# Forward pass of a three-layer hybrid attention network over 256 tokens

A Trainium2 kernel in Tile, and a series of changes to it. Each change is traced through the code, then its result is given.

The kernel runs 256 tokens through stages such as `gla`, `ffn`, `nsa`, `mix2` and `peer`, with the residual in `self.x` and the normalised, transposed operand in the pair `self.xh`, `self.xl`. Weight units arrive by DMA into `raw`, are split by the scalar and vector engines into `whi` and `wlo`, and are multiplied on the tensor engine in three products by `mm3`, accumulating in eight shared `ps` tiles. Side work is written as Python generators in `self.bg`, which `tick` advances one step at a time between units and `drain` runs to the end. In `nsa`, `second()` turns the `mix1` norm into `xh` and `xl` while the `kv_a` units run, and `heads` and `comp` are interleaved with the later queries. The framework derives the waits between conflicting accesses to a tile from the order in which the code issues them, so the order of generator steps decides which write a read sees.

## The inputs

The reference program's inputs, by name, type and shape:

~~~text
x: float32 [1, 256, 1024]
norm_mix: float32 [2, 1024]
norm_ffn: float32 [2, 1024]
gla_w_in: float32 [1, 1024, 3088]
gla_w_alpha_up: float32 [1, 16, 512]
gla_b_alpha: float32 [1, 512]
gla_norm: float32 [1, 4, 256]
gla_w_o: float32 [1, 1024, 1024]
kv_norm: float32 [1024]
nsa_w_kv: float32 [1024, 1536]
cmp_pe_k: float32 [32, 64]
cmp_pe_v: float32 [32, 64]
cmp_k_w1: float32 [2048, 256]
cmp_k_w2: float32 [256, 64]
cmp_v_w1: float32 [2048, 256]
cmp_v_w2: float32 [256, 64]
nsa_w_in: float32 [1, 1024, 1072]
nsa_w_o: float32 [1, 1024, 1024]
ffn_w_up: float32 [2, 1024, 5632]
ffn_conv_w: float32 [2, 3, 5632]
ffn_conv_b: float32 [2, 5632]
ffn_w_down: float32 [2, 2816, 1024]
norm_final: float32 [1024]
meta_tokens_2: float32 [16, 1024]
norm_mix_2: float32 [1, 1024]
w_in_2: float32 [1, 1024, 3600]
conv_qk_2: float32 [1, 4, 1024]
b_igate_2: float32 [1, 4]
b_fgate_m_2: float32 [1, 4]
m_out_norm_2: float32 [1, 512]
b_fgate_f_2: float32 [1, 8]
f_q_norm_2: float32 [1, 64]
f_k_norm_2: float32 [1, 64]
w_out_2: float32 [1, 1024, 1024]
norm_ffn_2: float32 [1, 1024]
peer_query_2: float32 [1, 1024, 2048]
peer_sub_keys_2: float32 [1, 8, 2, 128, 128]
peer_u_2: float32 [1, 16384, 1024]
peer_v_2: float32 [1, 16384, 1024]
~~~

## The kernel

This version passes the check below. Parts that the changes do not touch are left out, as marked.

~~~python
from contextlib import ExitStack
import concourse.bass as bass
import concourse.tile as tile
from concourse import mybir
F32 = mybir.dt.float32
F32R = mybir.dt.float32r
BF = mybir.dt.bfloat16
I32 = mybir.dt.int32
U32 = mybir.dt.uint32
AF = mybir.ActivationFunctionType
ALU = mybir.AluOpType
AX = mybir.AxisListType.X
PSUM = bass.MemoryType.PSUM
D = 1024
KT = 8
T = 256
NMETA = 16
L2 = T + NMETA
FF = 2816
NF = FF // 128
EPS = 1e-6
NEG = -1e30
class Pack:
    def __init__(self):
        self.parts, self.at, self.n = [], {}, 0
    def add(self, name, a):
        import numpy as np
        a = np.asarray(a, dtype=np.float32).reshape(128, -1)
        self.at[name] = (self.n, self.n + a.shape[1])
        self.n += a.shape[1]
        self.parts.append(a)
    def array(self):
        import numpy as np
        return np.ascontiguousarray(np.concatenate(self.parts, axis=1))
GAINS = ("mix0", "gla", "ffn0", "kv", "mix1", "ffn1", "fin", "mix2", "ffn2")
GLA_LEVELS = (64, 32, 16, 8, 4, 2, 1)
MASKED = (16, 8, 4, 2, 1)
def prep(inp):
# ... lines 39 to 41 left out
    def cols(v):
        return v.reshape(-1, 128).T
    def wunits(w):
        k, f = w.shape
        return np.ascontiguousarray(w.reshape(k // 128, 128, f // 128, 128).transpose(2, 1, 0, 3)).reshape(f // 128, 128, k)
    def tunits(w):
        k, f = w.shape
        return np.ascontiguousarray(w.reshape(k // 256, 2, 128, f // 512, 512).transpose(3, 0, 2, 1, 4)).reshape(f // 512 * (k // 256), 128, 1024)
    A = {}
# ... lines 51 to 64 left out
    PG = Pack()
# ... lines 66 to 83 left out
    PN = Pack()
# ... lines 85 to 87 left out
    PN.add("cos", np.tile(np.cos(ang), (4, 1)))
    PN.add("sin", np.tile(np.sin(ang), (4, 1)))
# ... lines 90 to 119 left out
    PM = Pack()
# ... lines 121 to 142 left out
class Net:
    RAW, SPL = 4, 4
    TT = ((0, 128), (128, 128))
    TM = ((0, NMETA), (NMETA, 128), (NMETA + 128, 128))
    def __init__(self, tc, A, at, stack):
        self.tc, self.nc, self.A, self.at = tc, tc.nc, A, at
        self.es = stack
        self.k = 0
        self.bg = []
        self.ctiles = {}
        self.right = None
# ... lines 154 to 156 left out
        self.pp = stack.enter_context(tc.tile_pool(name="ps", bufs=8, space=PSUM))
        self.ident = self.t(self.cp, [128, 128])
        self.neg = self.t(self.cp, [128, 8])
        self.nc.gpsimd.memset(self.ident, 0.0)
        self.nc.gpsimd.affine_select(self.ident, self.ident, pattern=[[-1, 128]], compare_op=ALU.not_equal, fill=1.0, base=0,
                                     channel_multiplier=1)
        self.nc.gpsimd.memset(self.neg, -0.5)
    def pool(self, name, stack=None, side=None):
        return (stack or self.es).enter_context(self.tc.tile_pool(name=name, bufs=1, side=side, reuse_waits="tile"))
    def t(self, pool, shape, dt=F32, tag=None, bufs=None):
        self.k += 1
        kw = {}
        if tag:
            kw["tag"] = tag
        if bufs:
            kw["bufs"] = bufs
        return pool.tile(shape, dt, name=f"{tag or 'v'}_{self.k}", **kw)
    def ps(self):
        self.k += 1
        return self.pp.tile([128, 512], F32, name=f"ps_{self.k}", tag="ps")
    def consts(self, name, pool):
        n = self.A[name].shape[1]
        t = self.t(pool, [128, n])
        self.nc.scalar.dma_start(t, self.A[name])
        self.ctiles[name] = t
    def cc(self, what, src="c0"):
        a, b = self.at[src][what]
        return self.ctiles[src][:, a:b]
    def tick(self, n=1):
        for _ in range(n):
            while self.bg:
                try:
                    next(self.bg[0])
                    break
                except StopIteration:
                    self.bg.pop(0)
    def drain(self):
        while self.bg:
            self.tick()
    def unit(self, ap):
        nc = self.nc
        raw = self.t(self.wp, [128, 1024], F32, tag="raw", bufs=self.RAW)
        nc.sync.dma_start(raw, ap)
        hi = self.t(self.wp, [128, 1024], F32R, tag="whi", bufs=self.SPL)
        nc.scalar.activation(hi, raw, AF.Copy)
        lo = self.t(self.wp, [128, 1024], F32R, tag="wlo", bufs=self.SPL)
        nc.vector.tensor_sub(lo, raw, hi.bitcast(F32))
        return hi, lo
    def split(self, hi, lo, src):
        self.nc.scalar.activation(hi, src, AF.Copy)
        self.nc.vector.tensor_sub(lo, src, hi.bitcast(F32))
    def mm3(self, o, lh, ll, rh, rl, first, last):
        nc = self.nc
        nc.tensor.matmul(o, lh, rh, start=first, stop=False)
        nc.tensor.matmul(o, lh, rl, start=False, stop=False)
        nc.tensor.matmul(o, ll, rh, start=False, stop=last)
    def unit_w(self, ap, xh, xl, n, o):
        hi, lo = self.unit(ap)
        for k in range(KT):
            s = slice(k * 128, (k + 1) * 128)
            self.mm3(o, hi[:, s], lo[:, s], xh[:, k, :n], xl[:, k, :n], k == 0, k == KT - 1)
    def gemm_w(self, units, xh, xl, n, evac, per=1, ticks=1):
        p = None
        for i in range(units.shape[0]):
            if i % per == 0:
                p = self.ps()
            self.unit_w(units[i], xh, xl, n, p[:, (i % per) * n:(i % per) * n + n])
            self.tick(ticks)
            if i % per == per - 1:
                evac(i // per, p)
    def gemm_t(self, units, xh, xl, tt, evac):
        for g in range(units.shape[0] // 4):
            ps = [self.ps() for _ in tt]
            for u in range(4):
                hi, lo = self.unit(units[4 * g + u])
                for j in range(2):
                    k = 2 * u + j
                    s = slice(512 * j, 512 * j + 512)
                    for o, (a, _) in zip(ps, tt):
                        a = slice(a, a + 128)
                        self.mm3(o, xh[:, k, a], xl[:, k, a], hi[:, s], lo[:, s], k == 0, k == KT - 1)
                self.tick()
            evac(g, ps)
    def root(self, pool, v, n, scale):
        r = self.t(pool, [128, n])
        self.nc.gpsimd.tensor_scalar(r, v, scale, EPS, op0=ALU.mult, op1=ALU.add)
        self.nc.gpsimd.tensor_tensor(r, r, self.neg[:, :n], op=ALU.pow)
        return r
    def rstd(self, pool, v, n, scale):
        nc = self.nc
        rows = v.shape[0]
        y = self.t(pool, [rows, n], tag=f"ny{n}", bufs=2)
        q = self.t(pool, [rows, n], tag=f"nq{n}", bufs=2)
        nc.vector.tensor_scalar(v, v, scale, EPS, op0=ALU.mult, op1=ALU.add)
        yi, vi = y.bitcast(I32), v.bitcast(I32)
        nc.vector.tensor_scalar(yi, vi, 1, None, op0=ALU.logical_shift_right)
# ... lines 253 to 258 left out
    def open_right(self, gains, extra=()):
        self.right = ExitStack()
        self.rp = self.pool(f"right{self.k}", self.right, "right")
        self.gains = {}
        for g in gains:
            t = self.gains[g] = self.t(self.rp, [128, D])
            i = GAINS.index(g)
            self.nc.scalar.dma_start(t, self.A["gains"][i:i + 1].to_broadcast([128, D]))
    def close_right(self):
        self.right.close()
    def xt(self, pool=None, n=T, tag="xt"):
        return [self.t(pool or self.ap, [128, KT, n], F32R, tag=tag + c, bufs=1) for c in "hl"]
    def turn_half(self, xn, hi, lo, k, at):
        p = self.ps()
        for j in range(4):
            self.nc.tensor.transpose(p[:, j * 128:(j + 1) * 128], xn[:, j * 128:(j + 1) * 128], self.ident)
        src = p.rearrange("p (k t) -> p k t", k=4)
        self.split(hi[:, k:k + 4, at:at + 128], lo[:, k:k + 4, at:at + 128], src)
    class Norm:
        def __init__(self, net, x, dests, at=0):
            self.n, self.x, self.dests, self.at = net, x, dests, at
            self.src = x
            self.ss = net.t(net.rp, [128, 4])
            self.xn = {}
        def half(self, t, g):
            return self.x[:, t, g * 512:(g + 1) * 512]
        def square(self, ss, t, g, x):
            sq = self.n.t(self.n.rp, [128, 512], BF, tag="sq", bufs=1)
            self.n.nc.vector.scalar_tensor_tensor(sq, x, 1.0 / D, x, op0=ALU.mult, op1=ALU.mult, accum_out=ss[:, 2 * t + g:2 * t + g + 1])
        def stat(self, t, g):
            self.square(self.ss, t, g, self.half(t, g))
        def pow(self, v):
            r = self.n.t(self.n.rp, [128, 1], tag="nr", bufs=4)
            self.n.nc.gpsimd.tensor_tensor(r, v, self.n.neg[:, 0:1], op=ALU.pow)
            return r
        def root(self, t):
            v = self.n.t(self.n.rp, [128, 1], tag="nv", bufs=4)
            self.n.nc.gpsimd.tensor_scalar(v, self.ss[:, 2 * t:2 * t + 1], self.ss[:, 2 * t + 1:2 * t + 2], EPS, op0=ALU.add, op1=ALU.add)
            return self.pow(v)
        def scale(self, t, i):
            for g in range(2):
                c = slice(g * 512, (g + 1) * 512)
                xn = self.xn[t, g, i] = self.n.t(self.n.rp, [128, 512], tag="xn", bufs=3)
                self.n.nc.vector.scalar_tensor_tensor(xn, self.src[:, t, c], self.rs[t], self.n.gains[self.dests[i][0]][:, c],
                                                      op0=ALU.mult, op1=ALU.mult)
        rs = {}
        def start(self, t):
            self.rs = {**self.rs, t: self.root(t)}
            self.scale(t, 0)
        def turn(self, t, g, i=0):
            _, hi, lo = self.dests[i]
            self.n.turn_half(self.xn[t, g, i], hi, lo, 4 * g, self.at + t * 128)
        def second(self):
            for t in range(2):
                self.scale(t, 1)
                yield
                for g in range(2):
                    self.turn(t, g, 1)
                    yield
    class Norm2(Norm):
        def __init__(self, net, x, dests, at):
            super().__init__(net, x, dests, at)
            self.s2 = net.t(net.rp, [128, 4])
            self.src = net.t(net.rp, [128, 2, D])
        def square(self, ss, t, g, x):
            sq = self.n.t(self.n.rp, [128, 512], BF, tag="sq", bufs=1)
            self.n.nc.scalar.activation(sq, x, AF.Square, scale=1.0 / 32.0, accum_out=ss[:, 2 * t + g:2 * t + g + 1])
        def stat(self, t, g):
            c = slice(g * 512, (g + 1) * 512)
            self.n.nc.vector.tensor_mul(self.src[:, t, c], self.half(t, g), self.n.gains["fin"][:, c])
            self.square(self.ss, t, g, self.half(t, g))
            self.square(self.s2, t, g, self.src[:, t, c])
        def root(self, t):
            nc = self.n.nc
            r = self.r = super().root(t)
            v = self.n.t(self.n.rp, [128, 1], tag="nv", bufs=4)
            nc.gpsimd.tensor_scalar(v, self.s2[:, 2 * t:2 * t + 1], self.s2[:, 2 * t + 1:2 * t + 2], r, op0=ALU.add, op1=ALU.mult)
            nc.gpsimd.tensor_scalar(v, v, r, EPS, op0=ALU.mult, op1=ALU.add)
            r2 = self.pow(v)
            nc.gpsimd.tensor_mul(r2, r2, r)
            return r2
        def start(self, t):
            super().start(t)
            self.n.nc.scalar.activation(self.x[:, t], self.src[:, t], AF.Copy, scale=self.r)
    def add_half(self, nrm, t, g, p):
        h = nrm.half(t, g)
        self.nc.vector.tensor_add(h, p, h)
        nrm.stat(t, g)
    class Residual:
        def __init__(self, net, units, xh, xl):
            self.n, self.units, self.xh, self.xl = net, units, xh, xl
            self.ps = None
            self.done = 0
        def prod(self, ps, t, u, un):
            hi, lo = un
            for j in range(2):
                k, s = 2 * u + j, slice(512 * j, 512 * j + 512)
                a = slice(t * 128, t * 128 + 128)
                self.n.mm3(ps[t], self.xh[:, k, a], self.xl[:, k, a], hi[:, s], lo[:, s], k == 0, k == KT - 1)
        def step(self):
            if not self.ps:
                self.ps = [self.n.ps() for _ in range(2)]
            un = self.n.unit(self.units[self.done])
            for t in range(2):
                self.prod(self.ps, t, self.done, un)
            self.done += 1
        def finish(self, nrm, fill=None):
            n = self.n
            while self.done < 4:
                self.step()
                n.tick()
            for t in range(2):
                n.add_half(nrm, t, 0, self.ps[t])
            ps = [n.ps() for _ in range(2)]
            un = []
            for u in range(4):
                un.append(n.unit(self.units[4 + u]))
                self.prod(ps, 0, u, un[u])
            n.add_half(nrm, 0, 1, ps[0])
# ... lines 378 to 387 left out
            nrm.turn(1, 1)
    def lead(self, units, xh, xl, tt):
        un = [self.unit(units[u]) for u in range(4)]
        ps = [self.ps() for _ in tt]
        def prod(i):
            a = slice(tt[i][0], tt[i][0] + 128)
            for u in range(4):
                for j in range(2):
                    k, s = 2 * u + j, slice(512 * j, 512 * j + 512)
                    self.mm3(ps[i], xh[:, k, a], xl[:, k, a], un[u][0][:, s], un[u][1][:, s], k == 0, k == KT - 1)
        for i in range(len(tt) - 1):
            prod(i)
        def rest():
            prod(len(tt) - 1)
            return ps
# ... lines 403 to 419 left out
    def gla(self):
        nc = self.nc
        with ExitStack() as es:
# ... lines 423 to 439 left out
            E = {}
# ... lines 441 to 443 left out
            def view(a, m):
                return a.rearrange("p (n u m) -> p n u m", u=2, m=m)
# ... lines 446 to 465 left out
            def decay(m):
                n = 512 // m
                e = E[m] = self.t(sp, [128, 1024])
                ev, bv = view(e, m), view(bf, m)
                r = bv[:, :, 0, m - 1:m].to_broadcast([128, n, m])
                nc.vector.tensor_sub(ev[:, :, 0], r, bv[:, :, 0])
                nc.vector.tensor_sub(ev[:, :, 1], bv[:, :, 1], r)
                nc.scalar.activation(e, e, AF.Exp, scale=1.0 / 16.0)
# ... lines 474 to 562 left out
            def evac_b(g, ps):
                for t in range(2):
                    s = slice((g % 2) * 512, (g % 2) * 512 + 512)
                    if g < 2:
                        nc.scalar.activation(v[:, t, s], ps[t], AF.Copy)
                    else:
                        nc.scalar.activation(rg[:, t, s], ps[t], AF.Silu)
# ... lines 570 to 577 left out
    def ffn(self, l, after, lead):
        nc = self.nc
        with ExitStack() as es:
# ... lines 581 to 583 left out
            cw = self.cc(f"conv{l}").rearrange("p (f u j) -> p f u j", u=2, j=4)
            def evac(i, p):
                if i == 0:
                    self.close_right()
                    nrm.append(after())
                u = self.t(sp, [128, 2, T], tag="u", bufs=3)
                for j in range(2):
                    w = cw[:, i, j]
                    o, s = u[:, j], p[:, j * T:(j + 1) * T]
                    nc.scalar.activation(o, s, AF.Identity, bias=w[:, 3:4], scale=w[:, 2:3])
                    nc.vector.scalar_tensor_tensor(o[:, 1:], s[:, :T - 1], w[:, 1:2], o[:, 1:], op0=ALU.mult, op1=ALU.add)
                    nc.vector.scalar_tensor_tensor(o[:, 2:], s[:, :T - 2], w[:, 0:1], o[:, 2:], op0=ALU.mult, op1=ALU.add)
                sg = self.t(sp, [128, T], tag="sg", bufs=3)
                nc.scalar.activation(sg, u[:, 0], AF.Silu)
                nc.vector.tensor_mul(sg, sg, u[:, 1])
                self.split(gh[:, i], gl[:, i], sg)
# ... lines 600 to 603 left out
            def prod(f, t, g):
                hi, lo = un[f]
                s, w = slice(t * 128, t * 128 + 128), slice(512 * g, 512 * g + 512)
                self.mm3(ps[t][g], gh[:, f, s], gl[:, f, s], hi[:, w], lo[:, w], f == 0, f == NF - 1)
            un = {}
            LAST = 4
# ... lines 610 to 616 left out
            for f in last:
                un[f] = self.unit(self.A[f"dn{l}"][f])
                prod(f, 0, 0)
            self.add_half(nrm, 0, 0, ps[0][0])
# ... lines 621 to 639 left out
    def before_nsa(self):
        self.open_right(["kv", "mix1"])
        self.kh, self.kl = self.xt(self.rp, tag="kt")
        return lambda: self.Norm(self, self.x, [("kv", self.kh, self.kl), ("mix1", self.xh, self.xl)])
    def nsa(self):
        nc = self.nc
        cn = lambda n: self.cc(n, "cn")
        with ExitStack() as es:
# ... lines 648 to 650 left out
            def load_w1(n, i):
                w = self.t(sp, [128, 4, 256], tag="w1", bufs=4)
                nc.sync.dma_start(w, self.A[f"cw1{n}"][:, 4 * i:4 * i + 4])
                w1.append(w)
            for i in range(4):
                load_w1("k", i)
            bcm = self.t(sp, [128, 128], BF)
            bid = self.t(sp, [128, 128], BF)
            nc.gpsimd.tensor_copy(bcm, cn("causal"))
            nc.gpsimd.tensor_copy(bid, self.ident)
            xh, xl, kh, kl = self.xh, self.xl, self.kh, self.kl
            kc = self.t(sp, [128, 2, 2, 16])
            vc = self.t(sp, [16, 256])
            vblk = self.t(sp, [128, 8, 2, 64])
            nc.gpsimd.memset(kc, 0.0)
            nc.gpsimd.memset(vc, 0.0)
            kT = self.t(sp, [128, 2, 2, T])
            qT = self.t(sp, [128, 8, T])
            qr = self.t(sp, [128, 8, T])
            vs = self.t(sp, [128, 2, 512])
            gt = self.t(sp, [128, 2, 48])
            pcT = self.t(sp, [128, 2, T])
            oh, ol = self.xt(sp)
            def rope(dst, raw):
                p = self.ps()
                nc.tensor.matmul(p, cn("rot"), raw.rearrange("p j t -> p (j t)"), start=True, stop=True)
                u = self.t(sp, [128, 2, T], tag="rp", bufs=1)
                nc.vector.tensor_mul(u, p.rearrange("p (j t) -> p j t", j=2), cn("sin")[:, None, :].to_broadcast([128, 2, T]))
                nc.gpsimd.tensor_mul(dst, raw, cn("cos")[:, None, :].to_broadcast([128, 2, T]))
                nc.vector.tensor_add(dst, dst, u)
            def rope_later(*a):
                yield
                rope(*a)
                yield
            xs = {}
            def spread(n, raw):
                yield
                xx = xs[n] = [self.t(sp, [128, 520]) for i in range(2)]
                nc.gpsimd.memset(xx[1][:, 512:], 0.0)
                for e in range(2):
                    p = self.ps()
                    nc.tensor.matmul(p, cn(f"dup{e}"), raw.rearrange("p j t -> p (j t)"), start=True, stop=True)
                    src = p.rearrange("p (j b s u) -> p j b s u", j=2, b=16, u=2)
                    for par in range(2):
                        r = slice(64 * par, 64 * par + 64)
                        for i in range(2):
                            nc.vector.tensor_add(xx[i][:, :512].rearrange("p (j e b s) -> p j e b s", j=2, e=2, s=8)[r, :, e],
                                                 src[r, :, :, :, par],
                                                 cn(f"pe{n}")[r, 8 * i:8 * i + 8][:, None, None, :].to_broadcast([64, 2, 16, 8]))
                yield
            def compress(n):
                xx = xs[n]
                ph = self.ps()
                for jj in range(16):
                    i = jj // 8
                    nc.tensor.matmul(ph[:64, :256], xx[i].rearrange("p (n s) -> p n s", s=8)[:, i:i + 64, jj % 8], w1[0][:, jj % 4],
                                     start=jj == 0, stop=jj == 15)
                    if jj % 4 == 3:
                        w1.pop(0)
                        if n == "k":
                            load_w1("v", jj // 4)
                        yield
                ge = self.t(sp, [64, 256], tag="ge", bufs=1)
                nc.scalar.activation(ge, ph[:64, :256], AF.Gelu_apprx_tanh)
                yield
                p = self.ps()
                for u in range(2):
                    nc.tensor.transpose(p[:, u * 64:u * 64 + 64], ge[:, u * 128:(u + 1) * 128], self.ident[:64, :64])
                gT = self.t(sp, [128, 2, 64], tag="geT", bufs=1)
                nc.vector.tensor_copy(gT.rearrange("p u n -> p (u n)"), p[:, :128])
                yield
                p = self.ps()
                if n == "k":
                    for u in range(2):
                        nc.tensor.matmul(p[:, :64], cn("w2k")[:, u * 128:(u + 1) * 128], gT[:, u], start=u == 0, stop=u == 1)
                    for par in range(2):
                        r = slice(64 * par, 64 * par + 64)
                        nc.vector.tensor_copy(kc[r, :, par, :15], p[r, :64].rearrange("p (j u n) -> p j u n", j=2, u=2)[:, :, par, :15])
                    yield
                    return
                for h in range(4):
                    for u in range(2):
                        nc.tensor.matmul(p[:15, h * 64:(h + 1) * 64], gT[:, u, h * 16:h * 16 + 15], cn("w2v")[:, u * 64:(u + 1) * 64],
                                         start=u == 0, stop=u == 1)
                nc.vector.tensor_copy(vc[:15], p[:15, :256])
                yield
                p = self.ps()
                nc.tensor.matmul(p[:, :256], cn("rep")[:16], vc, start=True, stop=True)
                for j in range(2):
                    nc.vector.tensor_mul(vblk[:, 4 * j:4 * j + 4],
                                         p[:, j * 128:(j + 1) * 128].rearrange("p (u d) -> p u d", u=2)[:, None].to_broadcast([128, 4, 2, 64]),
                                         cn("blk").rearrange("p (g u) -> p g u", u=2)[:, :, :, None].to_broadcast([128, 4, 2, 64]))
                yield
            later = []
            def evac_kv(i, p):
                raw = self.t(sp, [128, 2, T], tag="kraw", bufs=2)
                nc.scalar.activation(raw.rearrange("p j t -> p (j t)"), p, AF.Copy)
                self.bg.insert(0, spread("kv"[i], raw) if i < 2 else rope_later(kT[:, i - 2], raw))
                if i < 2:
                    self.bg.append(compress("kv"[i]))
            ps = self.rest()
            for t in range(2):
                nc.scalar.activation(vs[:, t], ps[t], AF.Copy)
            sec = self.nrm.second()
            self.bg.append(sec)
            self.gemm_w(self.A["kv_a"], kh, kl, T, evac_kv, per=2, ticks=2)
            for _ in sec:
                pass
            hi, lo = self.unit(self.A["nsa_q"][0])
            p = self.ps()
            for t in range(2):
                a = slice(t * 128, t * 128 + 128)
                for k in range(KT):
                    s = slice(k * 128, k * 128 + 48)
                    self.mm3(p[:, t * 48:(t + 1) * 48], xh[:, k, a], xl[:, k, a], hi[:, s], lo[:, s], k == 0, k == KT - 1)
            gf = gt.rearrange("p t c -> p (t c)")
            nc.scalar.activation(gf, p[:, :96], AF.Exp, scale=-1.0)
            nc.vector.tensor_scalar(gf, gf, 1.0, None, op0=ALU.add)
            nc.vector.reciprocal(gf, gf)
            def comp(j):
                pc = [self.ps() for _ in range(2)]
                ct = self.t(sp, [128, T], tag="ct", bufs=1)
                for i in range(2):
                    for g in range(2):
                        f = 2 * i + g
                        nc.tensor.matmul(pc[i][32 * f:32 * f + 32, :T], kc[:, j].rearrange("p u n -> p (u n)"), qT[:, 4 * j + f],
                                         start=True, stop=True, tile_position=(0, 32 * f))
                    a = slice(64 * i, 64 * i + 64)
                    nc.scalar.activation(ct[a], pc[i][a, :T], AF.Copy)
                yield
                p = self.ps()
                for t in range(2):
                    nc.tensor.transpose(p[:, t * 128:(t + 1) * 128], ct[:, t * 128:(t + 1) * 128], self.ident)
                sc = self.t(sp, [128, 2, 8, 16], tag="csc", bufs=1)
                full = [128, 2, 8, 16]
                m = self.t(sp, [128, 16], tag="cm", bufs=1)
                flat = sc.rearrange("p t h n -> p (t h) n")
                mk = lambda n: cn(n).rearrange("p (t n) -> p t n", t=2)[:, :, None].to_broadcast(full)
                mb = m[:, :, None].to_broadcast([128, 16, 16])
                nc.vector.tensor_add(sc, p[:, :256].rearrange("p (t h n) -> p t h n", t=2, h=8), mk("cmask"))
                nc.vector.tensor_reduce(m, flat, axis=AX, op=ALU.max)
                nc.vector.tensor_sub(flat, flat, mb)
                nc.scalar.activation(sc, sc, AF.Exp)
                yield
                nc.vector.tensor_mul(sc, sc, mk("cones"))
                nc.vector.tensor_reduce(m, flat, axis=AX, op=ALU.add)
                nc.vector.tensor_scalar(m, m, 1e-30, None, op0=ALU.max)
                nc.vector.reciprocal(m, m)
                m3 = m.rearrange("p (t h) -> p t h", t=2)
                nc.vector.tensor_mul(m3, m3, gt[:, :, 8 * j:8 * j + 8])
                nc.vector.tensor_mul(flat, flat, mb)
                yield
                p = self.ps()
                for t in range(2):
                    nc.tensor.transpose(p[:, t * 128:(t + 1) * 128], sc[:, t].rearrange("p h n -> p (h n)"), self.ident)
                nc.scalar.activation(pcT[:, j], p[:, :T], AF.Copy)
                yield
            S, PT, PO = {}, {}, {}
            def scores(h):
                f, par = divmod(h, 2)
                j = f // 4
                r = slice(64 * par, 64 * par + 64)
                b1, b0 = self.ps(), self.ps()
                mm = lambda o, l, rr, first=False, last=False: nc.tensor.matmul(o, l, rr, start=first, stop=last, skip_group_check=True)
                for br in range(2):
                    mm(b1[:, br * 256:(br + 1) * 256], qr[r, f, 128:], kT[r, br, j], br == 0)
                mm(b1.rearrange("p (u k) -> p u k", u=2)[:, :, 128:], bid, bcm[:, None, :].to_broadcast([128, 2, 128]), last=True)
                for br in range(2):
                    mm(b0[:, br * 128:(br + 1) * 128], qr[r, f, :128], kT[r, br, j, :128], br == 0)
                mm(b0[:, :256], bid, bcm[:, None, :].to_broadcast([128, 2, 128]), last=True)
                m = self.t(sp, [128, 2, 2], tag="sm", bufs=3)
                s = self.t(sp, [128, 2, 2], tag="ssum", bufs=3)
                pr = {}
                for t, b, n in ((1, b1, 256), (0, b0, 128)):
                    bv = b[:, :2 * n].rearrange("p (u k) -> p u k", u=2)
                    nc.vector.tensor_reduce(m[:, t], bv, axis=AX, op=ALU.max)
                    nc.vector.tensor_scalar(m[:, t], m[:, t], -1.0, None, op0=ALU.mult)
                    q = pr[t] = self.t(sp, [128, 2, n], tag=f"p{t}", bufs=2)
                    for br in range(2):
                        nc.scalar.activation(q[:, br], bv[:, br], AF.Exp, bias=m[:, t, br:br + 1], accum_out=s[:, t, br:br + 1])
                nc.vector.reciprocal(s, s)
                nc.vector.tensor_mul(s, s, gt[:, :, 16:48].rearrange("p t (b h) -> p t b h", b=2)[:, :, :, h])
                for t in (1, 0):
                    for br in range(2):
                        nc.vector.tensor_scalar(pr[t][:, br], pr[t][:, br], s[:, t, br:br + 1], None, op0=ALU.mult)
                S[h] = pr
            def turned(h):
                pr = S.pop(h)
                p1, p0 = self.ps(), self.ps()
                for c in range(2):
                    for br in range(2):
                        nc.tensor.transpose(p1[:, (2 * c + br) * 128:(2 * c + br + 1) * 128], pr[1][:, br, c * 128:(c + 1) * 128], self.ident)
                for br in range(2):
                    nc.tensor.transpose(p0[:, br * 128:(br + 1) * 128], pr[0][:, br], self.ident)
                t1 = self.t(sp, [128, 2, 2, 128], tag="pt1", bufs=2)
                t0 = self.t(sp, [128, 2, 128], tag="pt0", bufs=2)
                nc.scalar.activation(t1.rearrange("p c u k -> p (c u k)"), p1, AF.Copy)
                nc.vector.tensor_copy(t0.rearrange("p u k -> p (u k)"), p0[:, :256])
                PT[h] = t1, t0
            def values(h):
                f, par = divmod(h, 2)
                j = f // 4
                t1, t0 = PT.pop(h)
                mm = lambda o, l, rr, first=False, last=False: nc.tensor.matmul(o, l, rr, start=first, stop=last, skip_group_check=True)
                if par == 0:
                    PO[f] = self.ps()
                po = PO[f]
                r = slice(64 * par, 64 * par + 64)
                hk = 2 * j + par
                for br in range(2):
                    c = slice(br * 256 + hk * 64, br * 256 + hk * 64 + 64)
                    mm(po[r, 128:T], vs[:, 0, c], t1[:, 0, br], br == 0)
                    mm(po[r, :128], vs[:, 0, c], t0[:, br])
                    mm(po[r, 128:T], vs[:, 1, c], t1[:, 1, br])
                if par == 1:
                    mm(po[:, :T], vblk[:, f].rearrange("p u d -> p (u d)"), pcT[:, j], last=True)
                    self.split(oh[:, f], ol[:, f], PO.pop(f)[:, :T])
            def heads(a, b):
                for h in range(a, b):
# ... lines 870 to 876 left out
                if b == 16:
# ... lines 878 to 881 left out
                    yield
            qu = self.A["nsa_q"][1:]
            qp = {}
            def query(f):
                i, j = divmod(f, 2)
                if j == 0:
                    qp[i] = self.ps()
                self.unit_w(qu[f], xh, xl, T, qp[i][:, j * T:(j + 1) * T])
                if j:
                    q = qT[:, 2 * i:2 * i + 2]
                    nc.scalar.activation(q.rearrange("p j t -> p (j t)"), qp.pop(i), AF.Copy, scale=0.125)
            def ropes(i):
                rope(qr[:, 2 * i:2 * i + 2], qT[:, 2 * i:2 * i + 2])
            for f in range(4):
                query(f)
                self.tick()
                if f == 2:
                    ropes(0)
            res = self.Residual(self, self.A["nsa_o"], oh, ol)
            self.drain()
            self.close_right()
            self.open_right(["ffn1"])
            hg = heads(0, 16)
            c0, c1 = comp(0), comp(1)
            step = lambda g: next(g, None)
            query(4)
            ropes(1)
            step(c0)
            step(hg)
            query(5)
            step(c0)
            step(hg)
            step(hg)
            query(6)
            ropes(2)
            step(c0)
            step(hg)
            query(7)
            step(c0)
            step(c1)
            step(hg)
            step(hg)
            ropes(3)
            step(c1)
            for i in range(3):
                step(hg)
                step(hg)
                if i < 2:
                    step(c1)
            for h in range(6, 16):
                step(hg)
                if h in (8, 11, 14):
                    res.step()
                step(hg)
            for _ in hg:
                pass
            nrm = self.Norm(self, self.x, [("ffn1", self.xh, self.xl)])
            res.finish(nrm)
    def before_mix2(self):
        nc = self.nc
        self.open_right(["fin", "mix2"])
        meta = self.t(self.rp, [NMETA, D])
        nc.scalar.dma_start(meta, self.A["meta"])
        def make():
            ss = self.t(self.rp, [NMETA, 1])
            sq = self.t(self.rp, [NMETA, D])
            nc.scalar.activation(sq, meta, AF.Square, accum_out=ss)
            r = self.rstd(self.rp, ss, 1, 1.0 / D)
            nc.vector.scalar_tensor_tensor(sq, meta, r, self.gains["mix2"][:NMETA], op0=ALU.mult, op1=ALU.mult)
            p = self.ps()
            for k in range(KT):
                nc.tensor.transpose(p[:, k * NMETA:(k + 1) * NMETA], sq[:, k * 128:(k + 1) * 128], self.ident[:NMETA, :NMETA])
            self.split(self.xh[:, :, :NMETA], self.xl[:, :, :NMETA], p[:, :KT * NMETA].rearrange("p (k t) -> p k t", k=KT))
            return self.Norm2(self, self.x, [("mix2", self.xh, self.xl)], NMETA)
        return make
    def mix2(self):
        nc = self.nc
        cm = lambda n: self.cc(n, "cm")
        with ExitStack() as es:
            sp = self.pool("mix2", es)
            self.consts("cm", sp)
            bcm = self.t(sp, [128, 128], BF)
            bid = self.t(sp, [128, 128], BF)
            nc.gpsimd.tensor_copy(bcm, cm("causal"))
            nc.gpsimd.tensor_copy(bid, self.ident)
            sel = self.t(sp, [128, 12], F32R)
            nc.vector.tensor_copy(sel, cm("sel"))
# ... lines 969 to 971 left out
            TM = self.TM
            G = self.t(sp, [128, L2])
            Gh = self.t(sp, [128, L2], F32R)
            Gl = self.t(sp, [128, L2], F32R)
            gT = self.t(sp, [128, 3, 128])
            ones = self.t(sp, [128, L2])
            nc.gpsimd.memset(ones, 1.0)
# ... lines 979 to 986 left out
            E = [self.t(sp, [128, 4, T]) for _ in range(3)]
            STEPS = ((NMETA, 0), (128, 0), (128, 128))
            def gates(p):
                zb = self.t(sp, [128, L2])
                e = self.t(sp, [128, L2])
                nc.scalar.activation(zb, p[:, :L2], AF.Identity, bias=cm("bias"))
                nc.scalar.activation(e, zb, AF.Abs)
                nc.scalar.activation(e, e, AF.Exp, scale=-1.0)
                nc.scalar.activation(e, e, AF.Ln, bias=1.0)
                nc.vector.scalar_tensor_tensor(e, zb, 0.0, e, op0=ALU.min, op1=ALU.subtract)
                nc.vector.tensor_tensor_scan(G, ones, e, 0.0, op0=ALU.mult, op1=ALU.add)
                b0 = self.t(sp, [4, L2])
                nc.vector.tensor_copy(b0, G[32:36])
                nc.vector.tensor_sub(G[0:4], zb[0:4], b0)
                nc.vector.tensor_tensor_scan(b0, ones[0:4], G[0:4], 0.0, op0=ALU.mult, op1=ALU.max)
                nc.vector.tensor_copy(G[96:100], b0)
                self.split(Gh, Gl, G)
                for _ in range(4):
                    yield
                p = self.ps()
                for i, (a, n) in enumerate(TM):
                    nc.tensor.transpose(p[:n, i * 128:(i + 1) * 128], G[:, a:a + n], self.ident)
                nc.vector.tensor_copy(gT[:, 1:], p[:, 128:384].rearrange("p (i c) -> p i c", i=2))
                nc.vector.tensor_copy(gT[:NMETA, 0], p[:NMETA, 0:128])
                yield
                for h2 in range(2):
                    p = self.ps()
                    for j in range(2):
                        h = 2 * h2 + j
                        sl = sel[:, 8 + h:9 + h].to_broadcast([128, 128])
                        o = p[:, j * T:(j + 1) * T]
                        nc.tensor.matmul(o, sl, Gh[:, NMETA:], start=True, stop=False)
                        nc.tensor.matmul(o, sl, Gl[:, NMETA:], start=False, stop=True)
                        for i, (rows, c0) in enumerate(STEPS):
                            nc.vector.tensor_scalar(E[i][:rows, h, c0:], o[:rows, c0:], gT[:rows, i, h:h + 1], 0.0,
                                                    op0=ALU.subtract, op1=ALU.max)
                    yield
# ... lines 1024 to 1084 left out
            FP, FT, FO = {}, {}, {}
# ... lines 1086 to 1190 left out
            def evac_fv(g, ps):
                for i in range(3):
                    nc.scalar.activation(fv[:, i], ps[i], AF.Copy)
            def evac_mv(g, ps):
                for i in range(3):
                    nc.scalar.activation(mv[:, i, :, :128], ps[i].rearrange("p (h d) -> p h d", h=4), AF.Copy)
            def evac_mo(g, ps):
                for i in range(2):
                    nc.scalar.activation(so[:, i], ps[i], AF.Exp, scale=-1.0)
                    nc.vector.tensor_scalar(so[:, i], so[:, i], 1.0, None, op0=ALU.add)
                    nc.vector.reciprocal(so[:, i], so[:, i])
# ... lines 1202 to 1223 left out
    def peer(self, out):
        nc = self.nc
        NB = 16
        x, xh, xl = self.x, self.xh, self.xl
        with ExitStack() as es:
# ... lines 1229 to 1235 left out
            H = {}
            def hq(q):
                if q not in H:
                    H[q] = self.t(hb if q == 2 else hp, [128, 32, T], tag="H", bufs=1 if q == 2 else 2)
                return H[q]
            def u_pair(c):
                p = self.ps()
                for j in range(2):
                    self.unit_w(self.A["p_u"][2 * c + j], xh, xl, T, p[:, j * T:(j + 1) * T])
                    self.tick()
                q, i = divmod(2 * c, 32)
                nc.scalar.activation(hq(q)[:, i:i + 2].rearrange("p i t -> p (i t)"), p, AF.Gelu)
            ys = {}
            VL = 4
            def v_prod(c, un, w, t, g):
                s, d = slice(t * 128, t * 128 + 128), slice(512 * g, 512 * g + 512)
                self.mm3(ys[t, g], w[0][:, s], w[1][:, s], un[0][:, d], un[1][:, d], c == 0, c == 127)
# ... lines 1253 to 1261 left out
            def v_chunk(c):
                un, w = v_load(c)
                for t in range(2):
                    for g in range(2):
                        v_prod(c, un, w, t, g)
            def gates_batch(half, b, op):
# ... lines 1268 to 1271 left out
                B = self.t(op, [128, 128, NB], BF, tag="B", bufs=1)
# ... lines 1273 to 1300 left out
                def top16(v, ix, src, n):
                    nc.vector.max(v[:, 0:8], src)
                    nc.vector.max_index(ix[:, 0:8], v[:, 0:8], src)
                    rest = self.t(kp, [128, n], tag=f"rest{n}", bufs=2)
                    nc.vector.match_replace(rest, v[:, 0:8], src, -3.0e38)
                    nc.vector.max(v[:, 8:16], rest)
                    nc.vector.max_index(ix[:, 8:16], v[:, 8:16], rest)
# ... lines 1308 to 1402 left out
            def phase(fs, half=None):
                n = len(fs)
                bb = list(range(T // NB)) if half is not None else []
                for i, f in enumerate(fs):
                    f()
                    while bb and len(bb) > (T // NB) * (n - 3 - i) / (n - 2):
                        gates_batch(half, bb.pop(0), op)
            U = lambda a, b: [lambda c=c: u_pair(c) for c in range(a, b)]
            V = lambda a, b: [lambda c=c: v_chunk(c) for c in range(a, b)]
# ... lines 1412 to 1436 left out
def kernel(**inputs):
# ... lines 1438 to 1443 left out
    A = {k[3:]: nc.dram_tensor(k, v.shape, mybir.dt.from_np(v.dtype), kind="ExternalInput").ap() for k, v in arrays.items()}
    out = nc.dram_tensor("out_x", (T, D), F32, kind="ExternalOutput").ap()
# ... lines 1446 to 1450 left out
~~~

## The check

Each version is built for the chip and then run in the instruction-level simulator with its race detector on. The run must end, and the outputs must be finite and agree with the reference within bounds. A version can fail by a data race (a PSUM bank conflict among them), a semaphore race, a deadlock, NaN or inf, wrong values, a read of memory that it has not written, or a refusal by the build. The simulator fills memory that was never written with NaN and refuses most reads of bytes that still belong to an earlier tile. Tile gives a tile its slot at its first write; tiles of one tag take their slots in the order in which the code first writes them, while other ready work may be reordered; a deadlock over slots is found when the kernel is built.

## Change 1, to the kernel above

This one passes the check and is taken as given; some later changes start from it.

~~~diff
--- before.py
+++ after.py
@@ -321,7 +321,7 @@
             self.s2 = net.t(net.rp, [128, 4])
             self.src = net.t(net.rp, [128, 2, D])
         def square(self, ss, t, g, x):
-            sq = self.n.t(self.n.rp, [128, 512], BF, tag="sq", bufs=1)
+            sq = self.n.t(self.n.rp, [128, 512], BF, tag="sq", bufs=2)
             self.n.nc.scalar.activation(sq, x, AF.Square, scale=1.0 / 32.0, accum_out=ss[:, 2 * t + g:2 * t + g + 1])
         def stat(self, t, g):
             c = slice(g * 512, (g + 1) * 512)
@@ -710,7 +710,7 @@
                         if n == "k":
                             load_w1("v", jj // 4)
                         yield
-                ge = self.t(sp, [64, 256], tag="ge", bufs=1)
+                ge = self.t(sp, [64, 256], tag="ge", bufs=2)
                 nc.scalar.activation(ge, ph[:64, :256], AF.Gelu_apprx_tanh)
                 yield
                 p = self.ps()
~~~

## Change 2, on top of change 1

~~~diff
--- before.py
+++ after.py
@@ -215,13 +215,13 @@
         for k in range(KT):
             s = slice(k * 128, (k + 1) * 128)
             self.mm3(o, hi[:, s], lo[:, s], xh[:, k, :n], xl[:, k, :n], k == 0, k == KT - 1)
-    def gemm_w(self, units, xh, xl, n, evac, per=1, ticks=1):
+    def gemm_w(self, units, xh, xl, n, evac, per=1):
         p = None
         for i in range(units.shape[0]):
             if i % per == 0:
                 p = self.ps()
             self.unit_w(units[i], xh, xl, n, p[:, (i % per) * n:(i % per) * n + n])
-            self.tick(ticks)
+            self.tick()
             if i % per == per - 1:
                 evac(i // per, p)
     def gemm_t(self, units, xh, xl, tt, evac):
@@ -283,7 +283,7 @@
         def half(self, t, g):
             return self.x[:, t, g * 512:(g + 1) * 512]
         def square(self, ss, t, g, x):
-            sq = self.n.t(self.n.rp, [128, 512], BF, tag="sq", bufs=1)
+            sq = self.n.t(self.n.rp, [128, 512], BF, tag="sq", bufs=2)
             self.n.nc.vector.scalar_tensor_tensor(sq, x, 1.0 / D, x, op0=ALU.mult, op1=ALU.mult, accum_out=ss[:, 2 * t + g:2 * t + g + 1])
         def stat(self, t, g):
             self.square(self.ss, t, g, self.half(t, g))
@@ -298,7 +298,7 @@
         def scale(self, t, i):
             for g in range(2):
                 c = slice(g * 512, (g + 1) * 512)
-                xn = self.xn[t, g, i] = self.n.t(self.n.rp, [128, 512], tag="xn", bufs=3)
+                xn = self.xn[t, g, i] = self.n.t(self.n.rp, [128, 512], tag="xn", bufs=4)
                 self.n.nc.vector.scalar_tensor_tensor(xn, self.src[:, t, c], self.rs[t], self.n.gains[self.dests[i][0]][:, c],
                                                       op0=ALU.mult, op1=ALU.mult)
         rs = {}
@@ -682,10 +682,8 @@
                 yield
                 rope(*a)
                 yield
-            xs = {}
-            def spread(n, raw):
-                yield
-                xx = xs[n] = [self.t(sp, [128, 520]) for i in range(2)]
+            def compress(n, raw):
+                xx = [self.t(sp, [128, 520], tag=f"cx{i}", bufs=1) for i in range(2)]
                 nc.gpsimd.memset(xx[1][:, 512:], 0.0)
                 for e in range(2):
                     p = self.ps()
@@ -698,8 +696,6 @@
                                                  src[r, :, :, :, par],
                                                  cn(f"pe{n}")[r, 8 * i:8 * i + 8][:, None, None, :].to_broadcast([64, 2, 16, 8]))
                 yield
-            def compress(n):
-                xx = xs[n]
                 ph = self.ps()
                 for jj in range(16):
                     i = jj // 8
@@ -716,7 +712,7 @@
                 p = self.ps()
                 for u in range(2):
                     nc.tensor.transpose(p[:, u * 64:u * 64 + 64], ge[:, u * 128:(u + 1) * 128], self.ident[:64, :64])
-                gT = self.t(sp, [128, 2, 64], tag="geT", bufs=1)
+                gT = self.t(sp, [128, 2, 64], tag="geT", bufs=2)
                 nc.vector.tensor_copy(gT.rearrange("p u n -> p (u n)"), p[:, :128])
                 yield
                 p = self.ps()
@@ -745,17 +741,17 @@
             def evac_kv(i, p):
                 raw = self.t(sp, [128, 2, T], tag="kraw", bufs=2)
                 nc.scalar.activation(raw.rearrange("p j t -> p (j t)"), p, AF.Copy)
-                self.bg.insert(0, spread("kv"[i], raw) if i < 2 else rope_later(kT[:, i - 2], raw))
                 if i < 2:
-                    self.bg.append(compress("kv"[i]))
+                    self.bg.append(compress("kv"[i], raw))
+                else:
+                    self.bg.insert(0, rope_later(kT[:, i - 2], raw))
             ps = self.rest()
             for t in range(2):
                 nc.scalar.activation(vs[:, t], ps[t], AF.Copy)
-            sec = self.nrm.second()
-            self.bg.append(sec)
-            self.gemm_w(self.A["kv_a"], kh, kl, T, evac_kv, per=2, ticks=2)
-            for _ in sec:
-                pass
+            self.bg.append(self.nrm.second())
+            self.gemm_w(self.A["kv_a"], kh, kl, T, evac_kv, per=2)
+            while self.bg and len(self.bg) > 2:
+                self.tick()
             hi, lo = self.unit(self.A["nsa_q"][0])
             p = self.ps()
             for t in range(2):
@@ -928,11 +924,11 @@
                 step(hg)
                 if i < 2:
                     step(c1)
-            for h in range(6, 16):
-                step(hg)
-                if h in (8, 11, 14):
-                    res.step()
-                step(hg)
+            for f in range(4):
+                for i in range(4 if f < 3 else 9):
+                    step(hg)
+                    if i == 1 and f >= 1:
+                        res.step()
             for _ in hg:
                 pass
             nrm = self.Norm(self, self.x, [("ffn1", self.xh, self.xl)])
~~~

The change merges `spread` into `compress`, queues it at the end of `self.bg`, ticks once per unit, alters several `bufs` counts and moves the `res.step()` calls. Two things are to be checked: whether the first two `kraw` tiles can be read and released without waiting on `ps` tiles of the ropes that need the next two, and whether `oh` and `ol` are written before each `res.step()` reads them.

`evac_kv` runs after units 1, 3, 5 and 7 and writes a `raw` each time, into two `kraw` slots. `second()` now stands ahead of both `compress` generators and takes the ticks of units 0 to 5. The first two `raw` tiles are therefore unread when the third is due. Its `rope_later` goes to the front, and at unit 7 `cn("rot")` multiplies the third `raw` into a `ps` tile. Only afterwards does the `while` loop reach the first `compress`, whose `dup` products read the first `raw`.

The third `raw` needs a slot, and 2 of 2 are held. The first is freed only by the `dup` products. Their `ps` tiles are first written after the rope's `ps` tile, because one tag keeps code order. The rope's product reads the third `raw`. The circle is closed; `w1` and `whi` fill up behind it.

The three `res.step()` calls now follow 18, 22 and 26 `heads` steps instead of 17, 23 and 29. Slots are settled at build, so no read of `oh` is reached.

Verdict: it deadlocks.

Result: the version deadlocked.

~~~text
DeadlockException: Deadlock detected!
Tile cx1_623_3947 (needed by I-3948, InstMemset from kernel.py::687) is waiting for a slot of tag 'cx1' of pool 'nsa' (bufs=1); all of that tag's slots are held by cx1_590_3707.
Tile w1_602_3815 (needed by I-3816, InstDMACopy from kernel.py::653) is waiting for a slot of tag 'w1' of pool 'nsa' (bufs=4); all of that tag's slots are held by w1_528_3355, w1_529_3357, w1_530_3359, w1_531_3361.
Tile kraw_576_3629 (needed by I-3630, InstActivation from kernel.py::743) is waiting for a slot of tag 'kraw' of pool 'nsa' (bufs=2); all of that tag's slots are held by kraw_555_3478, kraw_566_3552.
Tile whi_615_3899 (needed by I-3900, InstActivation from kernel.py::201) is waiting for a slot of tag 'whi' of pool 'w' (bufs=4); all of that tag's slots are held by whi_594_3723, whi_599_3782, whi_604_3819, whi_609_3857.
[cut]
~~~

## Change 3, on top of change 1

~~~diff
--- before.py
+++ after.py
@@ -221,7 +221,7 @@
             if i % per == 0:
                 p = self.ps()
             self.unit_w(units[i], xh, xl, n, p[:, (i % per) * n:(i % per) * n + n])
-            self.tick(ticks)
+            self.tick()
             if i % per == per - 1:
                 evac(i // per, p)
     def gemm_t(self, units, xh, xl, tt, evac):
@@ -283,7 +283,7 @@
         def half(self, t, g):
             return self.x[:, t, g * 512:(g + 1) * 512]
         def square(self, ss, t, g, x):
-            sq = self.n.t(self.n.rp, [128, 512], BF, tag="sq", bufs=1)
+            sq = self.n.t(self.n.rp, [128, 512], BF, tag="sq", bufs=2)
             self.n.nc.vector.scalar_tensor_tensor(sq, x, 1.0 / D, x, op0=ALU.mult, op1=ALU.mult, accum_out=ss[:, 2 * t + g:2 * t + g + 1])
         def stat(self, t, g):
             self.square(self.ss, t, g, self.half(t, g))
@@ -321,7 +321,7 @@
             self.s2 = net.t(net.rp, [128, 4])
             self.src = net.t(net.rp, [128, 2, D])
         def square(self, ss, t, g, x):
-            sq = self.n.t(self.n.rp, [128, 512], BF, tag="sq", bufs=2)
+            sq = self.n.t(self.n.rp, [128, 512], BF, tag="sq", bufs=1)
             self.n.nc.scalar.activation(sq, x, AF.Square, scale=1.0 / 32.0, accum_out=ss[:, 2 * t + g:2 * t + g + 1])
         def stat(self, t, g):
             c = slice(g * 512, (g + 1) * 512)
@@ -710,7 +710,7 @@
                         if n == "k":
                             load_w1("v", jj // 4)
                         yield
-                ge = self.t(sp, [64, 256], tag="ge", bufs=2)
+                ge = self.t(sp, [64, 256], tag="ge", bufs=1)
                 nc.scalar.activation(ge, ph[:64, :256], AF.Gelu_apprx_tanh)
                 yield
                 p = self.ps()
~~~

The change makes `gemm_w` tick once per unit whatever `ticks` says, gives `Norm.square` two `sq` slots, and returns the `sq` of `Norm2` and `ge` to one slot. Two things are to be checked: whether `spread` reads each of the first two `kraw` tiles before a later `raw` needs its slot, and whether `xh` and `xl` are fully written by `second()` before the `nsa_q[0]` products.

`evac_kv` runs after units 1, 3, 5 and 7 and takes a `raw` each time from two `kraw` slots. Each `spread` is inserted at the front of `self.bg`. With one tick per unit, the first yields at unit 2 and reads its `raw` through the `dup` products at unit 3; the second does so at units 4 and 5. The third `raw` is written after unit 5's tick and the fourth after unit 7's, so both earlier tiles are read by products that stand ahead of any rope.

`second()` receives only the ticks of units 0 and 1: one `scale` and one `turn`. Its other four steps are run by `for _ in sec:`, which still precedes `hi, lo = self.unit(self.A["nsa_q"][0])`. All four `turn` calls, two token halves by two groups of four `k`, come before the products.

Beside `nsa`, the second `sq` slot costs 512 BF elements, 1 KiB per partition. The dropped `ge` slot returns 256 F32 elements, also 1 KiB, so `nsa` needs no more room than in the version it starts from. A `Norm` used beside another stage also takes 1 KiB more; the room left there is not among the printed lines.

Verdict: it passes the check.

Result: the version passed the check.

## Change 4, on top of change 3

~~~diff
--- before.py
+++ after.py
@@ -215,7 +215,7 @@
         for k in range(KT):
             s = slice(k * 128, (k + 1) * 128)
             self.mm3(o, hi[:, s], lo[:, s], xh[:, k, :n], xl[:, k, :n], k == 0, k == KT - 1)
-    def gemm_w(self, units, xh, xl, n, evac, per=1, ticks=1):
+    def gemm_w(self, units, xh, xl, n, evac, per=1):
         p = None
         for i in range(units.shape[0]):
             if i % per == 0:
@@ -283,7 +283,7 @@
         def half(self, t, g):
             return self.x[:, t, g * 512:(g + 1) * 512]
         def square(self, ss, t, g, x):
-            sq = self.n.t(self.n.rp, [128, 512], BF, tag="sq", bufs=2)
+            sq = self.n.t(self.n.rp, [128, 512], BF, tag="sq", bufs=1)
             self.n.nc.vector.scalar_tensor_tensor(sq, x, 1.0 / D, x, op0=ALU.mult, op1=ALU.mult, accum_out=ss[:, 2 * t + g:2 * t + g + 1])
         def stat(self, t, g):
             self.square(self.ss, t, g, self.half(t, g))
@@ -751,11 +751,8 @@
             ps = self.rest()
             for t in range(2):
                 nc.scalar.activation(vs[:, t], ps[t], AF.Copy)
-            sec = self.nrm.second()
-            self.bg.append(sec)
-            self.gemm_w(self.A["kv_a"], kh, kl, T, evac_kv, per=2, ticks=2)
-            for _ in sec:
-                pass
+            self.bg.append(self.nrm.second())
+            self.gemm_w(self.A["kv_a"], kh, kl, T, evac_kv, per=2)
             hi, lo = self.unit(self.A["nsa_q"][0])
             p = self.ps()
             for t in range(2):
~~~

The change removes the `ticks` parameter of `gemm_w`, returns the `sq` of `Norm.square` to one slot, and leaves `self.nrm.second()` to `self.bg` without the loop that ran it out. Two things are to be checked: whether every `turn` of `second()` into `xh` and `xl` is issued before the `nsa_q[0]` and `query` products read them, and whether no remaining caller of `gemm_w` passes `ticks`.

`second()` has six steps: for each `t`, one `scale` and two `turn` calls. Units 0 and 1 of `kv_a` tick it twice, giving `scale(0, 1)` and `turn(0, 0, 1)`. From then on `self.bg.insert(0, ...)` puts two `spread` and two `rope_later` generators ahead of it, and units 2 to 7 tick the first three of those.

At `nsa_q[0]` only `xh[:, 0:4, 0:128]` and its `xl` twin carry the `mix1` norm. The products read all eight `k` and all 256 tokens, so the rest comes from older contents of the pair. The ticks of `query(0)` and `query(1)` go to the last rope; that of `query(2)` issues `turn(0, 1, 1)`, and that of `query(3)` only a `scale`. Tokens 128 to 255 are turned in `self.drain()`, after four queries have filled `qT[:, 0:4]`. Waits follow code order, so these writes wait for the early reads.

The only printed `ticks=2` stood on the `kv_a` call and goes with the parameter, so that place holds. The gates and the queries of heads 0 to 7 use a wrong operand.

Verdict: it gives wrong values.

Result: the version gave wrong values.

~~~text
output 0 (1, 256, 1024): relative error 7.522e-01 (under 2e-2 is asked for); farthest at (0, 156, 0): -25.260316848754883 for 32.98357391357422
~~~
